# A change to a kernel

A Trainium2 kernel in raw Bass. Each change is traced through the code before it is run; then its result is given, and at the end why.

## The inputs

From the reference program:

~~~python
D_MODEL = 1024
BATCH = 1
SEQ = 1024
DEPTH = 1
DEC_BATCH = 8
DEC_SEQ = 1
PAST_LEN = 8192
PAGE_SIZE = 128
N_META = 16
MIX_WIDTH = D_MODEL
CONV_CH = MIX_WIDTH // 2
CONV_WIDTH = 3
RET_HEADS = 4
QK_DIM = (MIX_WIDTH // 2) // RET_HEADS
V_DIM = (MIX_WIDTH // 2) // RET_HEADS
RET_WIDTH = RET_HEADS * V_DIM
CHUNK = 128
D_FF = 4 * D_MODEL
ROPE_BASE = 10000.0
EPS = 1e-6
IN_WIDTHS = (CONV_CH, CONV_CH, CONV_CH, RET_HEADS * QK_DIM, RET_HEADS * QK_DIM, RET_WIDTH, RET_WIDTH)
IN_TOTAL = sum(IN_WIDTHS)
SPLITS = tuple(int(s) for s in np.cumsum(IN_WIDTHS)[:-1])
kernel_name = "hymba_conv_retention_decode_step"
_drawn_inputs = setup_inputs
def setup_inputs(seed: int = 0) -> dict:
    key = jax.random.key(seed)
    ks = jax.random.split(key, 16)
    f32 = jnp.float32
    return {
        "x_prompt": jax.random.normal(ks[0], (BATCH, SEQ, D_MODEL), f32),
        "x_sample": jax.random.normal(ks[1], (DEC_BATCH, DEC_SEQ, D_MODEL), f32),
        "cache_conv": jax.random.normal(ks[2], (DEPTH, DEC_BATCH, CONV_WIDTH - 1, CONV_CH), f32),
        "state_ret": 0.5 * jax.random.normal(ks[3], (DEPTH, DEC_BATCH, RET_HEADS, QK_DIM, V_DIM), f32),
        "meta_tokens": jax.random.normal(ks[4], (N_META, D_MODEL), f32),
        "norm_mix": 1.0 + 0.02 * jax.random.normal(ks[5], (DEPTH, D_MODEL), f32),
        "w_in": jax.random.normal(ks[6], (DEPTH, D_MODEL, IN_TOTAL), f32) * D_MODEL ** -0.5,
        "conv_w": jax.random.normal(ks[7], (DEPTH, CONV_WIDTH, CONV_CH), f32) * CONV_WIDTH ** -0.5,
        "w_out": jax.random.normal(ks[8], (DEPTH, MIX_WIDTH, D_MODEL), f32) * MIX_WIDTH ** -0.5,
        "norm_mlp": 1.0 + 0.02 * jax.random.normal(ks[9], (DEPTH, D_MODEL), f32),
        "w_up": jax.random.normal(ks[10], (DEPTH, D_MODEL, D_FF), f32) * D_MODEL ** -0.5,
        "w_down": jax.random.normal(ks[11], (DEPTH, D_FF, D_MODEL), f32) * D_FF ** -0.5,
        "norm_final": 1.0 + 0.02 * jax.random.normal(ks[12], (D_MODEL,), f32),
    }
def setup_inputs(seed=0):
    import zlib
    import numpy as np
    out = dict(_drawn_inputs(seed))
    spreads = {}
    factors = {'norm_mlp': 3.573, 'norm_final': 2.859}
    for name, (base, spread) in spreads.items():
        noise = np.random.default_rng([zlib.crc32(name.encode()), seed]).standard_normal(out[name].shape)
        drawn = base * np.exp(spread * noise) if base else spread * noise
        out[name] = __import__('jax').numpy.asarray(drawn.astype(out[name].dtype))
    for name, factor in factors.items():
        out[name] = (out[name] * factor).astype(out[name].dtype)
    return out
~~~

## The kernel

This version passes the check below. Parts that the changes do not touch are left out, as marked.

~~~python
from contextlib import ExitStack
import concourse.bass as bass
import numpy as np
from concourse import mybir
from concourse.alu_op_type import AluOpType as ALU
F32 = mybir.dt.float32
F32R = mybir.dt.float32r
ACT = mybir.ActivationFunctionType
P = 128
D = 1024
META = 16
SEQ = 1024
SAMPLES = 8
PAST = 8192
HEADS = 4
DFF = 4 * D
EPS = 1e-6
DK = 128
KT = D // P
PROMPT = META + SEQ
COLS = PROMPT + SAMPLES
XT = -(-COLS // P)
LAST = COLS - (XT - 1) * P
TAIL = PROMPT - (XT - 1) * P
NT = 3
TW = (COLS - META) // NT
START = [META + TW * t for t in range(NT)]
INUNITS = 6
CH = D // 2
SCALE = float(DK) ** -0.5
U0, C0, B0, Q0, K0, V0, G0 = (4 * i for i in range(7))
GMIX, GMLP, CW, CACHE = 0, KT, 2 * KT, 2 * KT + 12
PROWS = CACHE + SAMPLES * 2 * 4
GAM, GAMP, GAMT, KDEC, KDECT = range(5)
G_IN = 2 * XT
G_HEAD = INUNITS * NT
G_OUT = G_IN + HEADS * G_HEAD
U_IN = 4
U_OUT = U_IN + HEADS * INUNITS
LOADS_OUT = [1 + 2 * HEADS] * 3 + [1]
HALF = (COLS - META) // 2
TQ = HALF // 2
SEQ_OUT = [(n, l) for n in range(KT) for l in ((0, 1) if n < 4 else (1, 0))]
GROUPS = len(SEQ_OUT)
A_OP = ((0, 0), 1, (0, 1), 2, 0, (1, 1), 3)
BANK = (0, 1, 0, 1, 2, 1, 2)
STARTS = (True, True, False, False, True, False, False)
UNITS = DFF // P // 2
LASTU = UNITS - 1
BLOCKS = 8
DN = [(b, n, (0, 1)) for b in range(BLOCKS) for n in range(4 if b < BLOCKS - 1 else 1)] + [(BLOCKS - 1, n, (t,)) for t in range(2) for n in range(1, 4)]
ND = len(DN)
NW = 4 * BLOCKS
FINAL_AT = {(NW, 3): 0, (NW + 1, 0): 1, (NW + 1, 5): 2, (NW + 2, 3): 3}
NORM_AT = {(NW + 1, 1): 0, (NW + 1, 3): 1, (NW + 2, 1): 2, (NW + 2, 6): 3}
def dn_slot(wi):
    return wi - NW + 4 if wi >= NW - 2 else 1 if wi > 4 and wi % 2 else 0
ACC = [[(4, 1), (5, 1), (6, 1), (7, 1)], [(0, 1), (7, 0), (1, 1), (2, 1)], [(0, 0), (3, 1), (1, 0), (2, 0)], [(3, 0), (4, 0), (5, 0), (6, 0)]]
OF_STEP = (None, 1, 0, 3, 3, 2, 1)
FIRST_AT = (2, 3, 4, 6)
def cols(half):
    c0 = META + HALF * half
    return c0, c0 + HALF
def mid_step(n):
    return {0: {4: 0}, 1: {1: 1, 4: 2}, 2: {1: 3, 4: 4}, 3: {1: 5, 4: 6}}[n]
def wide(t, first=0):
    return (first, START[0] + TW) if t == 0 else (START[t], START[t] + TW)
CONV0 = META - 2
def unit_cols(n, t):
    return wide(t) if n < 2 else wide(t, CONV0) if n < 4 else narrow(t)
def narrow(t):
    return START[t], START[t] + TW
WARM = (7, 12)
AHEAD = {}
for _wi in range(5, 10):
    for _i in range(7):
        AHEAD.setdefault(min(28 + (28 * (_wi - 5) + 4 * _i) // 5 + 1, 55), []).append((_wi, _i))
FINAL = [(l, c, c + P) for l in range(2) for c in (0, P)] + [(0, 256, 384), (None, 496, HALF), (0, 384, 496), (1, 256, 384), (1, 384, 496)]
REST = 5
def chunk_step(half):
    return half - 15 if 15 <= half <= 15 + XT else None
def tok(i):
    return P * i, min(P * i + P, COLS)
def program(nc, io):
    ctx = ExitStack()
    with ctx:
        place = [16512]
        def at(name, shape, dt, offset):
            return nc.alloc_sbuf_tensor_at(name, [P, *shape], dt, offset=offset)
        def region(size):
            here = place[0]
            place[0] = here + -(-size // 32) * 32
            assert place[0] <= 229344, place[0]
            return here
        def sem(name):
            return ctx.enter_context(nc.semaphore(name))
# ... lines 97 to 112 left out
        OP = 4 * 4 * HALF
# ... lines 114 to 140 left out
        S = at("S", [P], F32, region(512))
# ... lines 142 to 156 left out
        O_END = o + 4 * OP
        S_LAST = z0 + 4 * OP
        S_NEXT = S_LAST + 4 * 2 * HALF
        assert S_NEXT + 4 * HALF <= ident_at
        OP_HI = (z0, a + 2 * OP, a, y, z0 + 2 * OP, y + 2 * OP, o)
        OP_LO = (z0 + OP, a + 3 * OP, a + OP, y + OP, z0 + 3 * OP, y + 3 * OP, o + OP)
# ... lines 163 to 168 left out
        up_raw = [at(f"up_raw{s}", [2, KT, P], F32, w + 8192 * (1 - s)) for s in range(2)]
        o2 = o + 2 * OP
        SLOT = [w2 + 4096 * i for i in range(4)] + [o2 + 4096 * i for i in range(3)]
        up_hi = [at(f"up_hi{i}", [4, P], F32R, SLOT[i]) for i in range(7)]
        up_lo = [at(f"up_lo{i}", [4, P], F32R, SLOT[i] + 2048) for i in range(7)]
        up_s = [at(f"up_s{i}", [512], F32, p) for i, p in enumerate((S_NEXT, o2 + 12288, O_END, o2 + 12288 + 2176))]
        up_s0 = [up_s[0], at("up_f1", [512], F32, w), at("up_f2", [512], F32, w + 2048), up_s[3]]
        std_row = [at("std_row0", [2, TQ], F32, o2 + 12288), at("std_row1", [2, TQ], F32, O_END)]
        std_col = at("std_col", [12], F32, S_NEXT + 2080)
        h_in = at("h_in", [4, HALF], F32, w)
        dn_raw = [at("dn_raw0", [4, 2, P], F32, w + OP), at("dn_raw1", [4, 2, P], F32, o2 + 12288)]
        dn_s = [at(f"dn_s{i}", [2, P], F32, w + OP + 4096 + 1024 * i if i < 3 else S_NEXT) for i in range(4)]
        assert OP + 4096 + 3072 <= 16384
        a1 = at("a1", [4, HALF], F32, o2)
        def mid_place(par, j, lo):
            at_q = 7 * par + j
            return (OP_LO if lo else OP_HI)[at_q // 2] + OP // 2 * (at_q % 2)
        m_hi = [[at(f"m_hi{p}_{j}", [2, HALF], F32R, mid_place(p, j, 0)) for j in range(7)] for p in range(2)]
        m_lo = [[at(f"m_lo{p}_{j}", [2, HALF], F32R, mid_place(p, j, 1)) for j in range(7)] for p in range(2)]
        m_raw = [[at(f"m_raw{p}_{j}", [2, HALF], F32, mid_place(p, j, 1)) for j in range(7)] for p in range(2)]
        SECOND = [w, w + 2048, w + 4096, w + 6144, w2 + 14336, o2 + OP, region(2048)]
        FREE = [mid_place(0, j, lo) for j in range(7) for lo in range(2)]
        def dn_place(n, i):
            if n == 0:
                return SLOT[i // 2] + 2048 * (i % 2)
            if n == 1:
                return SECOND[i]
            return FREE[(7 * (n - 2) + i) // 2] + 2048 * ((7 * (n - 2) + i) % 2)
# ... lines 197 to 202 left out
        def hid_half(n, l):
            return hid[:, n, META + HALF * l:META + HALF * l + HALF]
        def gain_at(n):
            return prm[:, GMLP + n:GMLP + n + 1]
        def acc(n, which):
            row, half = ACC[n][which]
            return hid[:, row, META + HALF * half:META + HALF * half + HALF]
        h_dram = nc.dram_tensor("h_dram", (P, KT, COLS - META), F32, kind="Internal").ap()
        s_dram = nc.dram_tensor("s_dram", (COLS - META,), F32, kind="Internal").ap()
        r_dram = nc.dram_tensor("r_dram", (COLS - META,), F32, kind="Internal").ap()
        m_dram = nc.dram_tensor("m_dram", (UNITS, P, 7, HALF), F32, kind="Internal").ap()
        pair = [ctx.enter_context(nc.psum_tensor(f"pair{i}", [P, 2, 512], F32)) for i in range(4)]
        bank = [pair[i // 2][:, i % 2, :] for i in range(8)]
        MAIN = bank[0:3]
        O_B, SC_B, KT_B, S_B, SMP_B = bank[3:8]
        XT_B = [(bank[3], bank[4]), (bank[5], bank[6])]
# ... lines 219 to 244 left out
        h_saved = [sem(f"h_saved{n}") for n in range(KT)]
        up_in, up_sums, up_high, up_ready = [sem("up_in0"), sem("up_in1")], sem("up_sums"), sem("up_high"), sem("up_ready")
        up_done, s1_done, x_copied, up_read = sem("up_done"), sem("s1_done"), sem("x_copied"), sem("up_read")
        up_scaled, mid_set, mid_sums = sem("up_scaled"), sem("mid_set"), sem("mid_sums")
        first_saved, rest_saved = [sem(f"first_saved{i}") for i in range(2)], [sem(f"rest_saved{i}") for i in range(2)]
        c22_saved, c21_saved = [sem(f"c22_saved{i}") for i in range(2)], [sem(f"c21_saved{i}") for i in range(2)]
        dn_in, dn_sums, dn_high, dn_ready = [sem("dn_in0"), sem("dn_in1")], sem("dn_sums"), sem("dn_high"), sem("dn_ready")
        dn_done, dn_read = sem("dn_done"), sem("dn_read")
        mid_in, mid_high, mid_ready = [sem(f"mid_in{j}") for j in range(7)], sem("mid_high"), sem("mid_ready")
        h_back, closed, gathered = [sem(f"h_back{i}") for i in range(4)], sem("closed"), sem("gathered")
        fT_done, fsq_done, fstd_done, frstd_done, f_ready = (sem(n) for n in (
            "fT_done", "fsq_done", "fstd_done", "frstd_done", "f_ready"))
        dve_own, passed = sem("dve_own"), sem("passed")
        def stores(passes, parity):
            return 16 * ((passes + 1 - parity) // 2)
        def wait_alone(engine, semaphore, value):
            engine.wait_ge(semaphore, value)
            engine.sem_inc(passed, 1)
        w_in_t = io["w_in"][0].rearrange("(k p) n -> p k n", p=P)
# ... lines 264 to 267 left out
        IN_TILES = [K0, Q0, U0, C0, G0, B0]
        K_ORDER = [k for k in range(KT) if k != HEADS - 1] + [HEADS - 1]
        def raw_loaded_in(h, n):
            return 16 * (2 + n // 3) + 32 * h
        def half_bank(i):
            return bank[BANK[i]]
        def out_pair(gi):
            return pair[gi % 3 if gi < 12 else 3 if gi == 12 else (gi - 1) % 3]
        def final_bank(i):
            return pair[(3, 2, 3, 2, 3, 2, 1, 0, 3)[i]]
        def final_rows(i):
            l, c0, c1 = FINAL[i]
            return (c1 - c0) * (2 if l is None else 1)
        def unit(slot, ktiles):
            return w_raw[:, slot, :].rearrange("p (k n) -> p k n", k=ktiles)
        block = ctx.enter_context(nc.Block())
        @block.sync
        def _(sp):
# ... lines 286 to 300 left out
            def load_v(u):
                sp.dma_start(unit(u, 2), w_in_t[:, 2 * u:2 * u + 2, V0 * P:(V0 + 4) * P]).then_inc(raw_in[u], 16)
# ... lines 303 to 330 left out
            def load_out(n):
                sp.wait_ge(w_ready, U_OUT + n - 1)
                sp.dma_start(unit(n % 2, KT), w_out_t[:, :, P * n:P * n + P]).then_inc(raw_in[n % 2], 16)
            def load_up(u):
                for i in range(2):
                    c0 = P * (u + UNITS * i)
                    sp.dma_start(up_raw[u % 2][:, i, :, :], w_up_t[:, :, c0:c0 + P]).then_inc(up_in[u % 2], 16)
            def save_h(n):
                sp.wait_ge(h_done, 2 * n + 2)
                sp.dma_start(h_dram[:, n, :], hid[:, n, META:COLS]).then_inc(h_saved[n], 16)
            for n in range(KT):
                load_out(n)
# ... lines 343 to 361 left out
            def store_row(q, j):
                which = (0, 6, 2).index(j)
                sp.wait_ge(mid_set, 4 * q + which + 1)
                sp.dma_start(m_dram[q, :, j, :], hid_half(j, 0)).then_inc((first_saved, c22_saved, c21_saved)[which][q % 2], 16)
            def store_sums(q):
                sp.wait_ge(mid_sums, 4 * q + 4)
                sp.dma_start(m_dram[q, :, 3:6, :], hid[:, 3:6, META:META + HALF]).then_inc(rest_saved[q % 2], 16)
                sp.dma_start(m_dram[q, :, 1, :], hid_half(1, 0)).then_inc(rest_saved[q % 2], 16)
            def load_down(wi):
                b, n = wi // 4, wi % 4
                for i in range(2):
                    for j in range(2):
                        c0 = P * (n + 4 * i)
                        sp.dma_start(dn_raw[wi % 2][:, 2 * i + j, :, :], w_down_t[:, 16 * j + 2 * b:16 * j + 2 * b + 2, c0:c0 + P]).then_inc(dn_in[wi % 2], 16)
            def load_mid(m):
                b, j = m // 7, m % 7
                for i in range(2):
                    sp.wait_ge(first_saved[i], stores(2 * b + 2, i))
                    sp.wait_ge(c22_saved[i], stores(2 * b + 2, i))
                    sp.wait_ge(c21_saved[i], stores(2 * b + 2, i))
                    sp.wait_ge(rest_saved[i], 2 * stores(2 * b + 2, i))
                if b:
                    sp.wait_ge(mid_high, m - 6)
                if b == 0:
                    sp.wait_ge(up_done, 7 * LASTU + j // 2 + 1)
                elif b == 1:
                    sp.wait_ge(up_done, 7 * UNITS)
                else:
                    sp.wait_ge(dn_done, 28 * (b - 1))
                sp.dma_start(m_raw[b % 2][j][:, :, :], m_dram[2 * b:2 * b + 2, :, j, :].rearrange("u p c -> p u c")).then_inc(mid_in[j], 16)
            def load_h(n, i):
                which = (1, 0, 3, 2)[i]
                f, l = n + 4 * (which // 2), which % 2
                if n:
                    sp.wait_ge(dn_read, 7 * (n - 1) + FIRST_AT[i])
                sp.dma_start(h_in[:, i, :], h_dram[:, f, HALF * l:HALF * l + HALF]).then_inc(h_back[i], 16)
            sp.wait_ge(up_ready, 7)
            load_up(2)
            for q in range(LASTU):
                store_row(q, 0)
                store_row(q, 6)
                store_row(q, 2)
                if q + 3 < UNITS:
                    sp.wait_ge(up_ready, 7 * q + 14)
                    load_up(q + 3)
# ... lines 407 to 411 left out
            for m in range(1, 5):
                load_mid(m)
            store_row(LASTU, 0)
            load_mid(5)
            load_mid(6)
            sp.wait_ge(up_ready, 7 * UNITS)
            load_down(1)
            store_row(LASTU, 6)
            store_row(LASTU, 2)
            for n in range(KT):
                sp.wait_ge(h_saved[n], 16)
            for i in range(4):
                load_h(0, i)
            load_mid(7)
            load_mid(8)
            for wi in range(NW):
                b, n = wi // 4, wi % 4
                if wi + 2 < NW:
                    sp.wait_ge(dn_ready, 7 * wi + 7)
                    load_down(wi + 2)
                if b == 0 and n < 3:
                    for i in range(4):
                        load_h(n + 1, i)
                if b < BLOCKS - 1:
                    for j in ((2,), (3, 4), (5, 6), ())[n] if b == 0 else ((0, 1, 2), (3, 4), (5, 6), ())[n]:
                        load_mid(7 * (b + 1) + j)
                if wi == 1:
                    store_sums(LASTU)
            sp.wait_ge(dn_done, 7 * (NW - 4))
            sp.dma_start(gain_f[:, :], io["norm_final"].unsqueeze(0).to_broadcast([P, D])).then_inc(gain_in, 16)
            for i, (l, c0, c1) in enumerate(FINAL):
                sp.wait_ge(f_ready, i + 1)
# ... lines 444 to 458 left out
        def _(pool):
            g = nc.gpsimd
            def gain(slot, loaded, gtile, ktiles=KT, k0=0):
                pool.wait_ge(raw_in[slot], loaded)
                wt = unit(slot, ktiles)
                gb = prm[:, gtile + k0:gtile + k0 + ktiles].unsqueeze(2).to_broadcast([P, ktiles, 1024 // ktiles])
                g.tensor_tensor(wt, wt, gb, ALU.mult).then_inc(w_gained, 1)
# ... lines 466 to 474 left out
            def head(h, last):
                for n in range(INUNITS):
# ... lines 477 to 480 left out
                    if n < 2:
                        for t in range(NT):
# ... lines 483 to 485 left out
                            dst = (k_rot, q_rot)[n]
                            g.tensor_tensor(dst[:, a0:a1], rot1[:, s, 0:a1 - a0], rot2[:, s, 0:a1 - a0], ALU.add).then_inc(rot_added, 1)
                    if n == 1:
                        pool.wait_ge(rot_added, 6 * h + 6)
# ... lines 490 to 508 left out
            def residual(n):
                g.tensor_tensor(hid[:, n, META:COLS], x_hi[:, n, META:COLS], x_lo[:, n, META:COLS], ALU.add).then_inc(xs_done, 1)
            def up_sum(u, i):
                raw = up_raw[u % 2]
# ... lines 513 to 524 left out
                if i == 0:
                    g.tensor_tensor(sums[0][:, :], a21, a22, ALU.add).then_inc(up_sums, 1)
                elif i == 1:
                    pool.wait_ge(up_sums, 4 * u + 1)
# ... lines 529 to 547 left out
            def down_sum(wi):
# ... lines 549 to 552 left out
                else:
                    pool.wait_ge(up_ready, 7 * UNITS)
                if wi == 1:
                    pool.wait_ge(mid_ready, 10)
                g.tensor_tensor(dn_s[0][:, :, :], a21, a22, ALU.add).then_inc(dn_sums, 1)
                pool.wait_ge(dn_sums, 4 * wi + 1)
                g.tensor_tensor(dn_s[1][:, :, :], dn_s[0][:, :, :], a11, ALU.subtract).then_inc(dn_sums, 1)
# ... lines 560 to 562 left out
            def down_low(wi, i):
                n = dn_slot(wi)
                src = dn_raw[wi % 2][:, 2 * A_OP[i][0] + A_OP[i][1], :, :] if i in (0, 2, 5) else dn_s[A_OP[i]][:, :, :]
                pool.wait_ge(dn_high, 7 * wi + i + 1)
                g.tensor_tensor(dn_lo[n][i][:, :, :], src, dn_hi[n][i][:, :, :], ALU.subtract).then_inc(dn_ready, 1)
            for wi in range(NW):
                down_sum(wi)
                for i in range(7):
                    down_low(wi, i)
            def close(q):
                b, n, ts = DN[q]
                c0, c1 = TQ * ts[0], TQ * (ts[-1] + 1)
                for which, seen in ((2, 1), (1, 2), (3, 5)):
                    pool.wait_ge(dn_read, 7 * q + (seen if q >= NW else 7))
                    c = acc(n, which)[:, c0:c1]
                    g.tensor_tensor(c, c, a1[:, n, c0:c1], ALU.add).then_inc(closed, 1)
            def gather(n):
                for which in range(4):
                    l = which % 2
                    g.tensor_copy(rest_f[:, n + 4 * (which // 2), 20 * l:20 * l + 20], acc(n, which)[:, 496:HALF]).then_inc(gathered, 1)
            for q in range(NW - 4, ND):
                close(q)
# ... lines 585 to 592 left out
        def _(act):
            s = nc.scalar
            def high(slot, dst_slot, used, dst=w_hi):
                if used is not None:
                    act.wait_ge(main_done, used)
                s.activation(dst[:, dst_slot, :], w_raw[:, slot, :], ACT.Copy).then_inc(w_high, 1)
            act.sem_inc(state_out, 16)
            act.sem_inc(S_out, 16)
            def x_high(i):
                c0, c1 = tok(i)
                for hf in range(2):
                    act.wait_ge(xT_done, 2 * i + hf + 1)
                    src = XT_B[i % 2][hf][:, :].rearrange("p (k c) -> p k c", c=P)[:, :, 0:c1 - c0]
                    s.activation(x_hi[:, 4 * hf:4 * hf + 4, c0:c1], src, ACT.Copy).then_inc(xhi_done, 1)
# ... lines 607 to 645 left out
            def y_high(parts, l):
                c0, c1 = cols(l)
                for k0, k1 in parts:
                    ins = s.activation(y_hi[:, k0:k1, l, :], y_raw[:, k0:k1, c0:c1], ACT.Copy)
                ins.then_inc(yhi_done, 1)
# ... lines 651 to 711 left out
            def square(gi):
                n, l = SEQ_OUT[gi]
                act.wait_ge(h_done, gi + 1)
                if gi == 0:
                    act.wait_ge(S_out, 16 * HEADS + 16)
                if gi > 2:
                    act.wait_ge(ssq_done, gi - 2)
                s.activation(ssq_h[:, l, :] if n == 0 else h_sq[:, :], hid_half(n, l), ACT.Square).then_inc(hsq_done, 1)
            def first_block(k):
                if k:
                    act.wait_ge(t1_done, k)
                s.activation(b_one[:, :], hid_half(k, 0), ACT.Copy, scale=gain_at(k)).then_inc(one_done, 1)
            def op_split(i, k):
# ... lines 725 to 732 left out
                if i in (1, 4):
                    s.activation(b_hi[i][:, k, :], src, ACT.Copy).then_inc(op_high[i], 1)
                else:
                    s.activation(b_hi[i][:, k, :], src, ACT.Copy, scale=gain_at(n)).then_inc(op_high[i], 1)
            def block_split(i):
                act.wait_ge(t3_done if i == 3 else t4_done, 4)
                act.wait_ge(main_done, G_OUT + GROUPS)
                n0 = 0 if i == 3 else 4
                s.activation(b_hi[i][:, :, :], hid[:, n0:n0 + 4, META:META + HALF], ACT.Copy).then_inc(op_high[i], 1)
            def std_rows(t):
                act.wait_ge(sum_done, t + 1)
                if t == 1:
                    act.wait_ge(ssq_done, GROUPS - 2)
                s.activation(std_row[t][0:1, :, :], pair[3][0:1, :, 0:TQ], ACT.Sqrt, scale=1.0 / D, bias=eps[0:1, :]).then_inc(std2_done, 1)
            def up_source(u, i):
                if i in (0, 2, 5):
                    r, c = A_OP[i]
                    return up_raw[u % 2][:, r, 4 * c:4 * c + 4, :]
                return (up_s if u else up_s0)[A_OP[i]][:, :].rearrange("p (k n) -> p k n", n=P)
            def up_split(u, i):
                if u:
                    act.wait_ge(up_done, 7 * (u - 1) + i + 1)
                else:
                    act.wait_ge(main_done, G_OUT + GROUPS - (2 if i < 2 else 0))
                if i in (0, 2, 5):
                    act.wait_ge(up_in[u % 2], 32 * (u // 2 + 1))
                else:
                    act.wait_ge(up_sums, 4 * u + A_OP[i] + 1)
                s.activation(up_hi[i][:, :, :], up_source(u, i), ACT.Copy).then_inc(up_high, 1)
# ... lines 762 to 773 left out
                    op_split(0, n)
                if gi in (2, 4, 6, 8):
                    op_split(4, gi // 2 - 1)
                if n >= 4:
                    op_split(1 if l == 1 else 2, n - 4)
            def down_split(wi, i):
                n = dn_slot(wi)
                if wi == 0:
                    act.wait_ge(up_done, 7 * LASTU + i // 2 + 1)
                elif wi < 5:
                    act.wait_ge(dn_done, 7 * (wi - 1) + i + 1)
                elif wi == 5:
                    act.wait_ge(dn_read, 7 * 4)
                elif n < 2:
                    act.wait_ge(dn_done, 7 * (wi - 2) + i + 1)
                else:
                    act.wait_ge(dn_done, 7 * (NW - 4))
                if i in (0, 2, 5):
                    act.wait_ge(dn_in[wi % 2], 64 * (wi // 2 + 1))
                    src = dn_raw[wi % 2][:, 2 * A_OP[i][0] + A_OP[i][1], :, :]
                else:
                    act.wait_ge(dn_sums, 4 * wi + A_OP[i] + 1)
                    src = dn_s[A_OP[i]][:, :, :]
                s.activation(dn_hi[n][i][:, :, :], src, ACT.Copy).then_inc(dn_high, 1)
            def mid_split(m):
                b, j = m // 7, m % 7
                act.wait_ge(mid_in[j], 16 * (b + 1))
                s.activation(m_hi[b % 2][j][:, :, :], m_raw[b % 2][j][:, :, :], ACT.Copy).then_inc(mid_high, 1)
            def squared(q, which):
                act.wait_ge(up_scaled, 4 * q + which + 1)
                x = (hid_half(0, 0), hid_half(6, 0), hid_half(2, 0), hid_half(3, 1))[which]
                s.activation(x, x, ACT.Square).then_inc(mid_set, 1)
            up_split(0, 2)
            SPLITS = {(0, 0): ((0, 3),), (0, 1): ((0, 4),), (0, 2): ((0, 5),), (0, 3): ((0, 6),), (0, 4): ((1, 0),), (0, 5): ((1, 1), (1, 2), (1, 3)),
                      (0, 6): (), (1, 0): ((1, 4), (1, 5)), (1, 1): ((1, 6), (2, 0)), (1, 2): ((2, 1),), (1, 3): ((2, 2),), (1, 4): ((2, 3), (2, 4))}
            for q in range(UNITS):
                for i in range(7):
                    if i == 0:
# ... lines 812 to 815 left out
                        else:
                            act.wait_ge(t4_done, 1)
                        act.wait_ge(up_done, 7 * q + 1)
                        s.activation(hid_half(0, 1).rearrange("p (t c) -> p t c", c=TQ), pair[0][:, :, 0:TQ], ACT.Copy).then_inc(s1_done, 1)
                        if q == 1:
# ... lines 821 to 824 left out
                    if q == 0 and i == 2:
                        act.wait_ge(up_done, 3)
                        act.wait_ge(op_low[3], 1)
                        s.activation(hid_half(0, 0).rearrange("p (t c) -> p t c", c=TQ), pair[0][:, :, 0:TQ], ACT.Copy).then_inc(x_copied, 1)
# ... lines 829 to 843 left out
                        block_split(3 + 2 * i)
                    if q == 0 and i == 2:
                        for k in range(4):
                            op_split(6, k)
            for q, (b, n, ts) in enumerate(DN):
                for i in range(7):
                    if b < BLOCKS - 1 and i in mid_step(n):
                        mid_split(7 * (b + 1) + mid_step(n)[i])
                    if q < 4:
                        down_split(q + 1, i)
                    elif q < 8:
                        for wi, j in AHEAD.get(7 * q + i, ()):
                            down_split(wi, j)
                    elif q + 2 < NW:
                        down_split(q + 2, i)
                    if q == 0 and i == 3:
                        squared(LASTU, 3)
                    if q == 0 and i == 0:
                        mid_split(6)
            for i in range(len(FINAL)):
# ... lines 864 to 871 left out
        def _(dve):
            d = nc.vector
            def low(slot, dst_slot, high_count, lo=w_lo, hi=w_hi):
                dve.wait_ge(w_high, high_count)
                d.tensor_tensor(lo[:, dst_slot, :], w_raw[:, slot, :], hi[:, dst_slot, :], ALU.subtract).then_inc(w_ready, 1)
# ... lines 877 to 879 left out
            def read_v(i):
                rows = tok(i)[1] - tok(i)[0]
                gi = max(2 * i - 1, 0)
                dve.wait_ge(main_done, gi + 1)
                d.tensor_scalar(v[0:rows, i, :], MAIN[gi % 3][0:rows, :], rstd_x[0:rows, i:i + 1], None, ALU.mult).then_inc(main_read, 1)
            def read_r(i):
                c0, c1 = tok(i)
                gi = 2 * i + 2 if i < XT - 1 else 2 * i + 1
                dve.wait_ge(main_done, gi + 1)
                d.tensor_copy(rstd_b[:, c0:c1], MAIN[gi % 3][:, 0:c1 - c0]).then_inc(main_read, 1)
            def row_rms(i):
                rows = tok(i)[1] - tok(i)[0]
                dve.wait_ge(stdx_done, i + 1)
                d.reciprocal(rstd_x[0:rows, i:i + 1], std_x[0:rows, i:i + 1]).then_inc(rstdx_done, 1)
                dve.wait_ge(rstdx_done, i + 1)
                d.tensor_scalar(diag[0:rows, i % 2, 0:rows], ident[0:rows, 0:rows], rstd_x[0:rows, i:i + 1], None, ALU.mult).then_inc(diag_done, 1)
            dve.wait_ge(ident_in, 16)
            def x_low(i):
                c0, c1 = tok(i)
                for hf in range(2):
                    dve.wait_ge(xhi_done, 2 * i + hf + 1)
                    src = XT_B[i % 2][hf][:, :].rearrange("p (k c) -> p k c", c=P)[:, :, 0:c1 - c0]
                    d.tensor_tensor(x_lo[:, 4 * hf:4 * hf + 4, c0:c1], src, x_hi[:, 4 * hf:4 * hf + 4, c0:c1], ALU.subtract).then_inc(xlo_done, 1)
            for i in range(XT):
                if i != 1:
# ... lines 905 to 927 left out
            OWN = 3
            def retention(h, step):
                if step:
# ... lines 931 to 936 left out
                    else:
                        dve.wait_ge(S_ready, 9 * h + c)
                        d.scalar_tensor_tensor(out=S[:, :], in0=S[:, :], scalar=hsc[:, bass.ds(h, 1), gp:gp + 1].rearrange("p a b -> p (a b)"),
                                               in1=S_B[:, 0:P], op0=ALU.mult, op1=ALU.add).then_inc(S_ready, 1)
                if step < XT:
                    c = step
# ... lines 943 to 945 left out
            def y_low(parts, l, count):
                c0, c1 = cols(l)
                dve.wait_ge(yhi_done, count)
                for k0, k1 in parts:
                    ins = d.tensor_tensor(y_lo[:, k0:k1, c0:c1], y_raw[:, k0:k1, c0:c1], y_hi[:, k0:k1, l, :], ALU.subtract)
                ins.then_inc(ylo_done, 1)
            def head(h, last):
                own = [0]
                def mine(ins):
                    own[0] += 1
                    ins.then_inc(dve_own, 1)
                    dve.wait_ge(dve_own, OWN * h + own[0])
# ... lines 958 to 1018 left out
                            def cw(r):
                                return prm[:, bass.ds(h + (CW + 4 * r), 1)]
                            def cache(r):
                                rows_ = prm[:, CACHE:PROWS].rearrange("p (b r c) -> p r c b", b=SAMPLES, r=2)
                                return rows_[:, r, bass.ds(h, 1), :]
# ... lines 1024 to 1026 left out
                            def cucols(c0, c1):
                                return cu[:, c0:c1].unsqueeze(1)
# ... lines 1029 to 1042 left out
            def halves(x):
                return x.rearrange("p (t c) -> p t c", c=TQ)
            def out_read(gi):
                n, l = SEQ_OUT[gi]
                dve.wait_ge(main_done, G_OUT + gi + 1)
                dve.wait_ge(xs_done, n + 1)
                hc = halves(hid_half(n, l))
                d.tensor_tensor(hc, out_pair(gi)[:, :, 0:TQ], hc, ALU.add).then_inc(h_done, 1)
            def square_sum(gi):
                l = SEQ_OUT[gi][1]
                dve.wait_ge(hsq_done, gi + 1)
                if gi > 2:
                    dve.wait_ge(ssq_done, gi - 2)
                d.tensor_tensor(ssq_h[:, l, :], ssq_h[:, l, :], h_sq[:, :], ALU.add).then_inc(ssq_done, 1)
# ... lines 1057 to 1078 left out
            def op_rest(i, k):
                n = k + 4 if i in (2, 6) else k
                dve.wait_ge(op_high[i], k + 1)
                src = hid_half(n, 1 if i in (1, 4, 6) else 0)
                if i in (1, 4):
                    if i == 4:
                        dve.wait_ge(conv_out, 48)
                    d.tensor_tensor(b_lo[i][:, k, :], src, b_hi[i][:, k, :], ALU.subtract).then_inc(op_low[i], 1)
                else:
                    d.scalar_tensor_tensor(out=b_lo[i][:, k, :], in0=src, scalar=gain_at(n), in1=b_hi[i][:, k, :], op0=ALU.mult, op1=ALU.subtract).then_inc(op_low[i], 1)
            def block_rest(i):
                dve.wait_ge(op_high[i], 1)
                n0 = 0 if i == 3 else 4
                d.tensor_tensor(b_lo[i][:, :, :], hid[:, n0:n0 + 4, META:META + HALF], b_hi[i][:, :, :], ALU.subtract).then_inc(op_low[i], 1)
            def up_low(u, i):
                dve.wait_ge(up_high, 7 * u + i + 1)
                if i in (0, 2, 5):
                    r, c = A_OP[i]
                    src = up_raw[u % 2][:, r, 4 * c:4 * c + 4, :]
                else:
                    src = (up_s if u else up_s0)[A_OP[i]][:, :].rearrange("p (k n) -> p k n", n=P)
                d.tensor_tensor(up_lo[i][:, :, :], src, up_hi[i][:, :, :], ALU.subtract).then_inc(up_ready, 1)
            COMBINES = {2: ((1, 0),), 4: ((1, 1),), 6: ((1, 2),), 8: ((1, 3), (2, 0)), 9: ((3, 0),), 10: ((2, 1),), 11: ((3, 1),), 12: ((2, 2),),
                        13: ((3, 2),), 14: ((2, 3),)}
            RESTS = {0: ((0, 0),), 2: ((0, 1),), 3: ((4, 0),), 4: ((0, 2),), 5: ((4, 1),), 6: ((0, 3),), 7: ((4, 2),), 9: ((4, 3), (1, 0)), 10: ((2, 0),),
# ... lines 1104 to 1126 left out
            def mid_low(m, half):
                b, j = m // 7, m % 7
                dve.wait_ge(mid_high, m + 1)
                d.tensor_tensor(m_lo[b % 2][j][:, half, :], m_raw[b % 2][j][:, half, :], m_hi[b % 2][j][:, half, :], ALU.subtract).then_inc(mid_ready, 1)
            def split(x):
                return x.rearrange("p (t c) -> p t c", c=TQ)
            s1, u2, u3, b12 = (halves(hid_half(row, 1)) for row in range(4))
            b11, b21, b22 = halves(hid_half(0, 0)), halves(hid_half(2, 0)), halves(hid_half(6, 0))
            r_cols = halves(r_all[:, :, :].rearrange("p l c -> p (l c)")[:, 0:HALF]), halves(r_all[:, :, :].rearrange("p l c -> p (l c)")[:, HALF:2 * HALF])
            def scaled(q, which):
                x = (b11, b22, b21, b12)[which]
                src = pair[0][:, :, 0:TQ] if q and which == 0 else x
                if which:
                    dve.wait_ge(up_read, 5 * q + which + 2)
                if q == 0:
                    if which == 0:
                        dve.wait_ge(x_copied, 1)
                    dve.wait_ge(r_in, 16)
                d.scalar_tensor_tensor(out=x, in0=src, scalar=0.0, in1=r_cols[which % 2], op0=ALU.max, op1=ALU.mult).then_inc(up_scaled, 1)
            def mid_sum(q, i):
                c11, t2, c21, t3, t1, t4, c22 = (hid_half(j, 0) for j in range(7))
# ... lines 1148 to 1161 left out
            LOWS = {(0, 0): (), (0, 1): ((0, 4),), (0, 2): (), (0, 3): (), (0, 4): ((0, 6),), (0, 5): ((1, 0), (1, 1)), (0, 6): ((1, 2), (1, 3)),
                    (1, 0): ((1, 4), (1, 5)), (1, 1): ((1, 6), (2, 0)), (1, 2): ((2, 1),), (1, 3): ((2, 2),), (1, 4): ((2, 3), (2, 4))}
            for q in range(UNITS):
                yb, zb = pair[1][:, :, 0:TQ], pair[2][:, :, 0:TQ]
                for i in range(7):
# ... lines 1167 to 1169 left out
                    if i == 1:
                        dve.wait_ge(up_done, 7 * q + 2)
                        dve.wait_ge(s1_done, q + 1)
                        d.tensor_tensor(u2, yb, s1, ALU.add).then_inc(up_read, 1)
                    if i == 2 and q:
                        dve.wait_ge(up_done, 7 * q + 3)
                        dve.wait_ge(first_saved[(q - 1) % 2], 16 * ((q - 1) // 2 + 1))
                        scaled(q, 0)
                    if i == 3:
                        dve.wait_ge(up_done, 7 * q + 4)
                        d.tensor_tensor(u3, yb, s1, ALU.add).then_inc(up_read, 1)
                    if i == 4:
                        dve.wait_ge(up_done, 7 * q + 5)
                        dve.wait_ge(up_read, 5 * q + 2)
                        if q:
                            dve.wait_ge(c22_saved[(q - 1) % 2], 16 * ((q - 1) // 2 + 1))
                        else:
                            dve.wait_ge(op_low[5], 1)
                        d.tensor_tensor(b22, zb, u3, ALU.add).then_inc(up_read, 1)
                    if i == 5:
                        dve.wait_ge(up_done, 7 * q + 6)
                        if q:
                            dve.wait_ge(c21_saved[(q - 1) % 2], 16 * ((q - 1) // 2 + 1))
                        d.tensor_tensor(b21, yb, s1, ALU.add).then_inc(up_read, 1)
                    if i == 6:
                        dve.wait_ge(up_done, 7 * q + 7)
                        d.tensor_tensor(b12, zb, u2, ALU.add).then_inc(up_read, 1)
                    if q == 0 and i == 1:
                        block_rest(3)
# ... lines 1199 to 1220 left out
                    if q == 0 and i == 6:
                        scaled(0, 2)
                        scaled(0, 3)
            def split(x):
                return x.rearrange("p (t c) -> p t c", c=TQ)
            def final_norm(i):
                rows = final_rows(i)
                dve.wait_ge(fstd_done, i + 1)
                d.reciprocal(rstd_f[0:rows, i % 2:i % 2 + 1], std_f[0:rows, i % 2:i % 2 + 1]).then_inc(frstd_done, 1)
                dve.wait_ge(frstd_done, i + 1)
                if i == 0:
                    dve.wait_ge(gain_in, 16)
                if i >= 4:
                    dve.wait_ge(y_stored[i % 4], 16 * (i // 4))
                d.scalar_tensor_tensor(out=y_out[i % 4][0:rows, :].rearrange("p (h c) -> p h c", h=2), in0=final_bank(i)[0:rows, :, :],
                                       scalar=rstd_f[0:rows, i % 2:i % 2 + 1], in1=gain_f[0:rows, :].rearrange("p (h c) -> p h c", h=2),
                                       op0=ALU.mult, op1=ALU.mult).then_inc(f_ready, 1)
            for q, (b, n, ts) in enumerate(DN):
                c0, c1 = TQ * ts[0], TQ * (ts[-1] + 1)
                for i in range(7):
                    src = half_bank(i)[:, 0:TQ].unsqueeze(1) if len(ts) == 1 else pair[BANK[i]][:, :, 0:TQ]
                    dve.wait_ge(dn_done, 7 * q + i + 1)
                    if (b, n) == (0, 2):
                        if i == 1:
                            dve.wait_ge(mid_sums, 4 * UNITS)
                        if i == 2:
                            dve.wait_ge(first_saved[LASTU % 2], stores(UNITS, LASTU % 2))
                        if i == 3:
                            dve.wait_ge(c21_saved[LASTU % 2], stores(UNITS, LASTU % 2))
                        if i == 5:
                            dve.wait_ge(rest_saved[LASTU % 2], 2 * stores(UNITS, LASTU % 2))
                            dve.wait_ge(c22_saved[LASTU % 2], stores(UNITS, LASTU % 2))
                    if i == 0:
                        to = split(a1[:, n, c0:c1])
                    else:
                        to = split(acc(n, OF_STEP[i])[:, c0:c1])
                    if i == 0 and b == 0:
                        d.tensor_copy(to, src).then_inc(dn_read, 1)
                    elif b == 0 and i in (1, 2, 3, 5):
                        k = (1, 2, 3, 5).index(i)
                        dve.wait_ge(h_back[k], 16 * n + 16)
                        d.tensor_tensor(to, src, split(h_in[:, k, :]), ALU.add).then_inc(dn_read, 1)
                    else:
                        if i == 4:
                            dve.wait_ge(dn_read, 7 * q + 4)
                        if q >= NW and i >= 5:
                            dve.wait_ge(closed, 3 * (q - NW + 4) + i - 4)
                        d.tensor_tensor(to, src, to, ALU.add).then_inc(dn_read, 1)
                    if q == 0 and i < 2:
                        mid_low(5 + i, 0)
                        mid_low(5 + i, 1)
                    if q == 0 and i == 2:
                        scaled(LASTU, 3)
                    if q == 1 and i < 4:
                        mid_sum(LASTU, i)
                    if b < BLOCKS - 1:
                        for back in (1, 2):
                            if i - back in mid_step(n):
                                mid_low(7 * (b + 1) + mid_step(n)[i - back], back - 1)
                    if (q, i) in NORM_AT:
                        final_norm(NORM_AT[(q, i)])
            for i in range(4, len(FINAL)):
                final_norm(i)
        @block.tensor
        def _(pe):
            m_ = nc.tensor
            def three(out, pairs, waits=None, middle=None):
                for i, (sh, sl, mh, ml) in enumerate(pairs):
                    if waits and i in waits:
                        pe.wait_ge(*waits[i])
                    m_.matmul(out, sh, mh, start=i == 0, stop=False)
                    m_.matmul(out, sh, ml, start=False, stop=False)
                    ins = m_.matmul(out, sl, mh, start=False, stop=i == len(pairs) - 1)
                    if middle and i == len(pairs) // 2 - 1:
                        middle()
                return ins
            def transposes(i):
                c0, c1 = tok(i)
                rows = c1 - c0
                pe.wait_ge(x_in[i % 3], 16 * (i // 3 + 1) + 16 * (i % 3 == 0) + 16 * (i == XT - 1))
                if i >= 2:
                    pe.wait_ge(xlo_done, 2 * i - 2)
                for k in range(KT):
                    ins = m_.transpose(XT_B[i % 2][k // 4][:, P * (k % 4):P * (k % 4) + rows], x_raw[0:rows, i % 3, P * k:P * k + P], ident[0:rows, 0:rows])
                    if k % 4 == 3:
                        ins.then_inc(xT_done, 1)
# ... lines 1307 to 1323 left out
            def rms_columns(i):
                c0, c1 = tok(i)
                rows = c1 - c0
                gi = 2 * i + 2 if i < XT - 1 else 2 * i + 1
                pe.wait_ge(diag_done, i + 1)
                pe.wait_ge(main_read, gi - 2)
                m_.matmul(MAIN[gi % 3][:, 0:rows], ones[0:rows, :], diag[0:rows, i % 2, 0:rows], start=True, stop=True).then_inc(main_done, 1)
            def keep_warm(n):
                for _ in range(n):
                    m_.matmul(MAIN[2][:, 0:P], ones[:, :], ones[:, :], start=True, stop=True)
# ... lines 1334 to 1347 left out
            def w_pairs(slot, src_hi, src_lo, a0, a1, order=range(KT), width=P, n0=0, hi=w_hi, lo=w_lo):
                return [(hi[:, slot, width * k + n0:width * k + n0 + P], lo[:, slot, width * k + n0:width * k + n0 + P],
                         src_hi[:, k, a0:a1], src_lo[:, k, a0:a1]) for k in order]
# ... lines 1351 to 1387 left out
                            def middle():
                                retention(h, chunk_step(2 * j))
# ... lines 1390 to 1441 left out
            def row_sums(t):
                pe.wait_ge(ssq_done, GROUPS - 2)
                pe.wait_ge(crows_ready, 1)
                if t:
                    pe.wait_ge(std2_done, 1)
                for l in range(2):
                    ins = m_.matmul(pair[3][:, l, 0:TQ], ones[:, :], ssq_h[:, l, TQ * t:TQ * t + TQ], start=True, stop=True)
                ins.then_inc(sum_done, 1)
            for gi in range(GROUPS):
                out_group(gi)
            def product(to, shs, sls, mhs, mls, i):
                last = len(mhs) - 1
                more = not STARTS[i]
                for k in range(len(mhs)):
                    m_.matmul(to, shs[k], mhs[k], start=STARTS[i] and k == 0, stop=False, skip_group_check=more)
                    m_.matmul(to, shs[k], mls[k], start=False, stop=False, skip_group_check=more)
                    ins = m_.matmul(to, sls[k], mhs[k], start=False, stop=k == last, skip_group_check=more)
                return ins
# ... lines 1460 to 1559 left out
_INS = ["x_prompt", "x_sample", "cache_conv", "state_ret", "meta_tokens", "norm_mix", "w_in", "conv_w",
        "w_out", "norm_mlp", "w_up", "w_down", "norm_final"]
_OUTS = {
# ... lines 1563 to 1569 left out
def kernel(**inputs):
# ... lines 1571 to 1578 left out
    for name, a in arrays.items():
        io[name[:-5]] = nc.dram_tensor(name, a.shape, mybir.dt.from_np(a.dtype), kind="ExternalInput").ap()
    for name, shape in _OUTS.items():
        io[name] = nc.dram_tensor(name + "_dram", shape, F32, kind="ExternalOutput").ap()
    io["v_smp"] = nc.dram_tensor("v_smp_dram", (SAMPLES, CH), F32, kind="Internal").ap()
# ... lines 1584 to 1587 left out
~~~

## The check

Each version is built for the chip and then run in the instruction-level simulator with its race detector on. The run must end, and the outputs must be finite and agree with the reference within bounds. A version can fail by a data race, a semaphore race, a deadlock, NaN or inf, wrong values, a read of memory that it has not written, or a refusal by the build. The simulator fills memory that was never written with NaN and refuses most reads of bytes that still belong to an earlier tile.

## Change 1, to the kernel above

~~~diff
--- before.py
+++ after.py
@@ -54,7 +54,7 @@
 FINAL_AT = {(NW, 3): 0, (NW + 1, 0): 1, (NW + 1, 5): 2, (NW + 2, 3): 3}
 NORM_AT = {(NW + 1, 1): 0, (NW + 1, 3): 1, (NW + 2, 1): 2, (NW + 2, 6): 3}
 def dn_slot(wi):
-    return wi - NW + 4 if wi >= NW - 2 else 1 if wi > 4 and wi % 2 else 0
+    return wi - NW + 4 if wi >= NW - 2 else wi % 2
 ACC = [[(4, 1), (5, 1), (6, 1), (7, 1)], [(0, 1), (7, 0), (1, 1), (2, 1)], [(0, 0), (3, 1), (1, 0), (2, 0)], [(3, 0), (4, 0), (5, 0), (6, 0)]]
 OF_STEP = (None, 1, 0, 3, 3, 2, 1)
 FIRST_AT = (2, 3, 4, 6)
@@ -72,9 +72,10 @@
     return START[t], START[t] + TW
 WARM = (7, 12)
 AHEAD = {}
-for _wi in range(5, 10):
+for _wi in range(1, 6):
     for _i in range(7):
-        AHEAD.setdefault(min(28 + (28 * (_wi - 5) + 4 * _i) // 5 + 1, 55), []).append((_wi, _i))
+        AHEAD.setdefault(min((28 * (_wi - 1) + 4 * _i) // 5 + 1, 27), []).append((_wi, _i))
+RES = [(r % 4, r // 4) for r in range(16)]
 FINAL = [(l, c, c + P) for l in range(2) for c in (0, P)] + [(0, 256, 384), (None, 496, HALF), (0, 384, 496), (1, 256, 384), (1, 384, 496)]
 REST = 5
 def chunk_step(half):
@@ -175,7 +176,7 @@
         up_s0 = [up_s[0], at("up_f1", [512], F32, w), at("up_f2", [512], F32, w + 2048), up_s[3]]
         std_row = [at("std_row0", [2, TQ], F32, o2 + 12288), at("std_row1", [2, TQ], F32, O_END)]
         std_col = at("std_col", [12], F32, S_NEXT + 2080)
-        h_in = at("h_in", [4, HALF], F32, w)
+        h_in = at("h_in", [HALF], F32, O_END)
         dn_raw = [at("dn_raw0", [4, 2, P], F32, w + OP), at("dn_raw1", [4, 2, P], F32, o2 + 12288)]
         dn_s = [at(f"dn_s{i}", [2, P], F32, w + OP + 4096 + 1024 * i if i < 3 else S_NEXT) for i in range(4)]
         assert OP + 4096 + 3072 <= 16384
@@ -251,7 +252,7 @@
         dn_in, dn_sums, dn_high, dn_ready = [sem("dn_in0"), sem("dn_in1")], sem("dn_sums"), sem("dn_high"), sem("dn_ready")
         dn_done, dn_read = sem("dn_done"), sem("dn_read")
         mid_in, mid_high, mid_ready = [sem(f"mid_in{j}") for j in range(7)], sem("mid_high"), sem("mid_ready")
-        h_back, closed, gathered = [sem(f"h_back{i}") for i in range(4)], sem("closed"), sem("gathered")
+        h_back, h_added, closed, gathered = sem("h_back"), sem("h_added"), sem("closed"), sem("gathered")
         fT_done, fsq_done, fstd_done, frstd_done, f_ready = (sem(n) for n in (
             "fT_done", "fsq_done", "fstd_done", "frstd_done", "f_ready"))
         dve_own, passed = sem("dve_own"), sem("passed")
@@ -389,12 +390,13 @@
                 else:
                     sp.wait_ge(dn_done, 28 * (b - 1))
                 sp.dma_start(m_raw[b % 2][j][:, :, :], m_dram[2 * b:2 * b + 2, :, j, :].rearrange("u p c -> p u c")).then_inc(mid_in[j], 16)
-            def load_h(n, i):
-                which = (1, 0, 3, 2)[i]
+            def load_h(r):
+                n, which = RES[r]
                 f, l = n + 4 * (which // 2), which % 2
-                if n:
-                    sp.wait_ge(dn_read, 7 * (n - 1) + FIRST_AT[i])
-                sp.dma_start(h_in[:, i, :], h_dram[:, f, HALF * l:HALF * l + HALF]).then_inc(h_back[i], 16)
+                sp.wait_ge(h_saved[f], 16)
+                if r:
+                    sp.wait_ge(h_added, r)
+                sp.dma_start(h_in[:, :], h_dram[:, f, HALF * l:HALF * l + HALF]).then_inc(h_back, 16)
             sp.wait_ge(up_ready, 7)
             load_up(2)
             for q in range(LASTU):
@@ -418,10 +420,6 @@
             load_down(1)
             store_row(LASTU, 6)
             store_row(LASTU, 2)
-            for n in range(KT):
-                sp.wait_ge(h_saved[n], 16)
-            for i in range(4):
-                load_h(0, i)
             load_mid(7)
             load_mid(8)
             for wi in range(NW):
@@ -429,9 +427,8 @@
                 if wi + 2 < NW:
                     sp.wait_ge(dn_ready, 7 * wi + 7)
                     load_down(wi + 2)
-                if b == 0 and n < 3:
-                    for i in range(4):
-                        load_h(n + 1, i)
+                if 3 <= wi < 19:
+                    load_h(wi - 3)
                 if b < BLOCKS - 1:
                     for j in ((2,), (3, 4), (5, 6), ())[n] if b == 0 else ((0, 1, 2), (3, 4), (5, 6), ())[n]:
                         load_mid(7 * (b + 1) + j)
@@ -780,10 +777,8 @@
                 n = dn_slot(wi)
                 if wi == 0:
                     act.wait_ge(up_done, 7 * LASTU + i // 2 + 1)
-                elif wi < 5:
-                    act.wait_ge(dn_done, 7 * (wi - 1) + i + 1)
-                elif wi == 5:
-                    act.wait_ge(dn_read, 7 * 4)
+                elif wi == 1:
+                    act.wait_ge(up_done, 7 * UNITS)
                 elif n < 2:
                     act.wait_ge(dn_done, 7 * (wi - 2) + i + 1)
                 else:
@@ -850,8 +845,6 @@
                     if b < BLOCKS - 1 and i in mid_step(n):
                         mid_split(7 * (b + 1) + mid_step(n)[i])
                     if q < 4:
-                        down_split(q + 1, i)
-                    elif q < 8:
                         for wi, j in AHEAD.get(7 * q + i, ()):
                             down_split(wi, j)
                     elif q + 2 < NW:
@@ -1257,9 +1250,7 @@
                     if i == 0 and b == 0:
                         d.tensor_copy(to, src).then_inc(dn_read, 1)
                     elif b == 0 and i in (1, 2, 3, 5):
-                        k = (1, 2, 3, 5).index(i)
-                        dve.wait_ge(h_back[k], 16 * n + 16)
-                        d.tensor_tensor(to, src, split(h_in[:, k, :]), ALU.add).then_inc(dn_read, 1)
+                        d.tensor_copy(to, src).then_inc(dn_read, 1)
                     else:
                         if i == 4:
                             dve.wait_ge(dn_read, 7 * q + 4)
@@ -1277,6 +1268,12 @@
                         for back in (1, 2):
                             if i - back in mid_step(n):
                                 mid_low(7 * (b + 1) + mid_step(n)[i - back], back - 1)
+                    if i == 3 and 6 <= q < 22:
+                        r = q - 6
+                        c = acc(RES[r][0], RES[r][1])
+                        dve.wait_ge(h_back, 16 * r + 16)
+                        dve.wait_ge(dn_read, 7 * (q - 1))
+                        d.tensor_tensor(c, c, h_in[:, :], ALU.add).then_inc(h_added, 1)
                     if (q, i) in NORM_AT:
                         final_norm(NORM_AT[(q, i)])
             for i in range(4, len(FINAL)):
~~~

### Trace

**Step 1. Hunks in order.**
- `dn_slot`: the operand slot of down unit `wi` becomes `wi % 2` for every `wi` < 30; 30 and 31 keep slots 2 and 3.
- `AHEAD`: splits of units 1..5 are spread over steps 1..27; `RES` lists 16 (n, which) pairs.
- `h_in`: from `[4, HALF]` at `w` to `[HALF]` (2064 bytes) at `O_END`.
- Semaphores: four `h_back` become one; `h_added` is new.
- SP: `load_h(r)` waits `h_saved[f]` and, for r > 0, `h_added >= r`; the preload before `load_mid(7)` is gone; the call is now in the `wi` loop for 3 <= wi < 19.
- ACT: `down_split(1, i)` waits `up_done >= 7*UNITS`; units 2..5 wait `dn_done` of wi-2; q < 4 uses `AHEAD`, q >= 4 uses `down_split(q + 2, i)`.
- DVE: block 0 copies instead of adding `h_in`; a residual add per q in 6..21 at i == 3 increments `h_added`.

**Step 2. Constants.** HALF = 516, TQ = 258, OP = 8256 bytes, UNITS = 16, LASTU = 15, BLOCKS = 8, NW = 32.

**Step 3. Is each unit split exactly once, in order?** wi = 1 falls at steps 1,1,2,3,4,5,5; wi = 2 at 6,7,8,9,9,10,11; wi = 3 at 12,13,13,14,15,16,17; wi = 4 at 17,18,19,20,21,21,22; wi = 5 at 23,24,24,25,26,27,27. At step 17 the entry of wi = 3 was appended before that of wi = 4. Then q = 4 gives unit 6, and q = 29 gives unit 31. The `dn_high` counts keep their order.

**Step 4. May slot 1 be written while q = 0 runs?** Slot 1 is `SECOND`: `w` to `w + 8192`, `w2 + 14336`, `o2 + 8256`, and its own region.
- `up_raw[1]` lies at `w` and held unit 15. `up_done >= 112` follows the last up matmuls, which needed the splits and rests read from it.
- `w2 + 14336` is `up_lo[3]`, and `o2 + 8256` lies in `SLOT[6]`; both were read by those matmuls.
- `a1` occupies `o2` to `o2 + 8256` and stops where `SECOND[5]` begins. `dn_raw0` begins at `w + 8256`, past `w + 8192`.
- The old `h_in` at `w` would have met this, and it has moved.

The wait `act.wait_ge(up_done, 7 * UNITS)` orders the first write. For the third unit, slot 0, `dn_done >= i + 1` orders operand i after its matmuls of q = 0.

**Step 5. Are `dn_s` and `dn_raw` safe with earlier splits?** `down_low` waits `dn_high >= 7*wi + i + 1` for all seven before the next `down_sum`, so ACT has finished with `dn_s`. `load_down(wi + 2)` follows `dn_ready >= 7*wi + 7`. Some lines of `down_sum` are left out; nothing here rests on them.

**Step 6. `h_in` at `O_END`.** `std_row1` has the same 2064 bytes there and `up_s[2]` has 2048. The first load comes at SP wi = 3, after `dn_ready >= 28`, long after both were read. What the left-out layout lines put there for the final phase is not shown, but the last residual add is at q = 21.

**Step 7. The residual arithmetic.** At q = 6 and i = 3, r = 0 targets `acc(0, 0)`, whose block 0 copy was at q = 0. r = 15 is (3, 3) at q = 21. Each r maps to one accumulator, as `f = n + 4*(which // 2)`, `l = which % 2` did before. `dn_read >= 7*(q - 1)` covers completed updates of row set r % 4; q = 6 has n = 2 and r = 0 has n = 0, so the two differ by two. The copies are legal PSUM reads on the Vector engine.

**Step 8. Does SP always get past `load_h`?** The SP body at `wi` is, in order: wait `dn_ready >= 7*wi + 7`, `load_down(wi + 2)`, `load_h(wi - 3)`, then the `load_mid` calls.
- wi = 3: `load_h(0)` has no `h_added` wait; n = 3 loads no mid.
- wi = 4: `load_down(6)`, then `load_h(1)` with `sp.wait_ge(h_added, 1)`. Only afterwards come `load_mid(14)`, `load_mid(15)`, `load_mid(16)` (b = 1, n = 0, j = 0, 1, 2).

The first `h_added` increment is at DVE q = 6, i = 3. The question is whether DVE can get from q = 4 to q = 6 without mid operand 14.

**Step 9. DVE at q = 4.** Here b = 1, n = 0, and `mid_step(0)` is `{4: 0}`. At i = 5, back = 1, the code calls `mid_low(7 * (b + 1) + 0, 0)`, which is `mid_low(14, 0)`. It begins with `dve.wait_ge(mid_high, 15)`.

`mid_high` rises only in `mid_split`, once per m in ACT order, so 15 needs `mid_split(14)`, placed at q = 4, i = 4. That one begins with `act.wait_ge(mid_in[0], 16 * 3)`. The three increments of 16 on `mid_in[0]` are those of loads m = 0, 7 and 14. Operands up to 8 are issued before the `wi` loop, and block b = 0 of that loop issues 9 to 13. Number 14 is issued only at wi = 4, behind the blocked `load_h(1)`.

**Step 10. The cycle.** SP holds at `h_added >= 1` and has not issued `load_mid(14)`. ACT holds in `mid_split(14)` at `mid_in[0] >= 48`. DVE holds in `mid_low(14, 0)` at `mid_high >= 15`, before q = 6. `h_added` stays 0. No other printed line increments `h_added`, and each engine takes its own waits in program order, so no timing breaks the ring.

**Step 11. Can DVE be stopped earlier?** Unit 6 is not needed before the stall. PE at q = 4 needs weight unit 4 and mid operands 7 to 13, issued by SP wi = 0..2 and split during q = 0..3. At q = 1, `store_sums(15)` waits `mid_sums`, which DVE reaches after mid operands 8 and 9, issued by then. So execution reaches q = 4.

**Step 12. Weighing.** Slot reuse, the early splits and the new `h_in` place show no unordered access before the stall. The ring over `h_added`, `mid_in[0]` and `mid_high` closes on every schedule. The forecast is a hang at down step q = 4, with SP in `load_h(1)`, ACT in `mid_split(14)` and DVE in `mid_low(14, 0)`.

Verdict before the run: it deadlocks (chance of passing: 3 in 100).

### Result

The version deadlocked.

~~~text
DeadlockException: Deadlock detected!
simulate(): machine quiescent with 42 timeline(s) still parked — deadlock:
  core 0 I-12826: parked on SemWait { wait: SyncWait { sync_type: semaphore, id: 230, ant_name: Some("dn_read"), wait_mode: sem_ge_imm, wait_value: Some(36), wait_reg: None }, receive_overhead_ns: 29 }
  core 0 I-1926: parked on SemWait { wait: SyncWait { sync_type: semaphore, id: 227, ant_name: Some("dn_high"), wait_mode: sem_ge_imm, wait_value: Some(47), wait_reg: None }, receive_overhead_ns: 35 }
~~~

## Trying a fix

Step 10 found this ring. `dn_high` 47 is 7*6+4+1: Pool's `down_low(6, 4)` needs the split behind ACT's stopped `mid_split(14)`. DVE stops at `dn_read` 34, below 36. Loading two units later frees it; copies also no longer take the `h_saved` order through `h_back`.

~~~diff
--- before.py
+++ after.py
@@ -428,6 +428,6 @@
                     sp.wait_ge(dn_ready, 7 * wi + 7)
                     load_down(wi + 2)
-                if 3 <= wi < 19:
-                    load_h(wi - 3)
+                if 5 <= wi < 21:
+                    load_h(wi - 5)
                 if b < BLOCKS - 1:
                     for j in ((2,), (3, 4), (5, 6), ())[n] if b == 0 else ((0, 1, 2), (3, 4), (5, 6), ())[n]:
@@ -1251,4 +1251,7 @@
                         d.tensor_copy(to, src).then_inc(dn_read, 1)
                     elif b == 0 and i in (1, 2, 3, 5):
+                        if q == 0 and i == 1:
+                            for k in range(KT):
+                                dve.wait_ge(h_saved[k], 16)
                         d.tensor_copy(to, src).then_inc(dn_read, 1)
                     else:
~~~

Load r now waits at SP wi = r + 5 for the add at DVE q = r + 5, i = 3. Mid operands needed by then come from earlier iterations, `load_down(r + 7)` precedes the wait, and operand 0 of a block is split only at i = 4. All 16 loads remain. The `h_saved` waits protect rows still being stored. The remaining risk is `O_END` or another reuse in left-out lines after q = 4; success is likely. Chance of passing: 77 in 100.

The patched version passed the check.

The pass confirms that the shifted loads open the cycle, a cure that keeps the single `h_in` and the delayed adds; the patched version was not run on a chip. Each load now comes one unit before its add. "protect rows still being stored" is unproven: no printed line shows a store still open at q = 0. The eight `h_saved` waits repeat an order that left-out lines already give.

## Why change 1 failed

The rule comes from the code: SP must not wait, ahead of a load, on a step that needs that load. The failing version's wait at `wi` > 3 needed the add at q = `wi` + 2; the patched one needs the add at q = `wi`, i = 3. In the original kernel `load_h(n + 1, i)` waited on `dn_read` of step q = n, not beyond `wi`. A chip would hang too, since the waits form a true cycle.

The trace in hindsight. The forecast of a deadlock was right, and steps 8 to 10 decided it.

Step 3 is false in "wi = 5 at 23,24,24,25,26,27,27": the true steps are 23,24,25,25,26,27,27.

Step 11 is false in "which DVE reaches after mid operands 8 and 9": `mid_sum(LASTU, 3)` runs at q = 1, i = 3, before `mid_low(9, 0)` at i = 5.

Step 11 is also false in "mid operands 7 to 13, issued by SP wi = 0..2", if it means that those iterations issue all seven: operands 7 and 8 are issued before the `wi` loop, as step 9 says, and wi = 0..2 issue 9 to 13.

None of these alters the cycle. Step 6 rested partly on the left-out layout, and step 11 on left-out PE and `mid_sum` lines. The message settles that execution reached q = 4. The patched version passed with `h_in` at `O_END`, so that place held through the last residual add.

The trace did not weigh that the removed preload also put every `h_saved` wait ahead of the block 0 writes to `hid`, through `h_back`. The failing run reached q = 4, past the block 0 copies, with no race reported: left-out lines keep that order.

To carry over. When a load gated by a later consumer is inserted into an in-order DMA issue loop, compute which step its wait needs and check that no load issued behind it is required to reach that step.
